# A change to a kernel

A Trainium2 kernel in raw Bass. Each change is traced through the code before it is run; then its result is given, and at the end why.

## The inputs

From the reference program:

~~~python
D_MODEL = 1024
BATCH = 1
SEQ = 256
DEPTH = 4
DEC_BATCH = 1
DEC_SEQ = 64
PAST_LEN = 128
CHUNK = 64
N_MIXERS = 3
N_A = (DEPTH + 2) // 3
N_B = (DEPTH + 1) // 3
N_C = DEPTH // 3
NORM_EPS = 1e-6
ROPE_THETA = 500000.0
Q_BLOCK = 128
A_HEADS = 16
A_HEAD_DIM = 64
A_KV_HEADS = 2
A_ROT = A_HEAD_DIM // 4
IDX_HEADS = 8
IDX_DIM = 64
IDX_ROT = IDX_DIM // 4
TOPK_MAX = 256
A_O_Q = A_HEADS * A_HEAD_DIM
A_O_K = A_O_Q + A_KV_HEADS * A_HEAD_DIM
A_O_V = A_O_K + A_KV_HEADS * A_HEAD_DIM
A_O_QI = A_O_V + IDX_HEADS * IDX_DIM
A_O_KI = A_O_QI + IDX_DIM
A_IN = A_O_KI + IDX_HEADS
B_HEAD_DIM = 64
B_HEADS = D_MODEL // B_HEAD_DIM
B_DECAY_LORA = 64
B_ICL_LORA = 64
B_GATE_LORA = 128
B_GN_EPS = 64e-5
C_HEADS = 16
C_NOPE = 64
C_ROPE = 32
C_V = 64
C_Q_RANK = 512
C_KV_RANK = 256
C_IN = C_Q_RANK + C_KV_RANK + C_ROPE
D_FF = 2816
CONV_W = 3
kernel_name = 'hybrid_dsa_rwkv7_mla_convffn_step'
F32 = jnp.float32
~~~

The reference program's inputs, by name, type and shape:

~~~text
x_prompt: float32 [1, 256, 1024]
x_sample: float32 [1, 64, 1024]
cache_a_k: float32 [2, 1, 128, 2, 64]
cache_a_v: float32 [2, 1, 128, 2, 64]
cache_a_idx: float32 [2, 1, 128, 64]
state_b_wkv: float32 [1, 1, 16, 64, 64]
state_b_shift: float32 [1, 1, 1024]
cache_c_latent: float32 [1, 1, 128, 256]
cache_c_rope: float32 [1, 1, 128, 32]
state_ffn_conv: float32 [4, 1, 2, 5632]
n_mix: float32 [4, 1024]
n_ffn: float32 [4, 1024]
n_final: float32 [1024]
a_w_in: float32 [2, 1024, 1864]
a_w_out: float32 [2, 1024, 1024]
b_mu: float32 [1, 6, 1024]
b_w_rkv: float32 [1, 3, 1024, 1024]
b_w0: float32 [1, 1024]
b_w1: float32 [1, 1024, 64]
b_w2: float32 [1, 64, 1024]
b_a0: float32 [1, 1024]
b_a1: float32 [1, 1024, 64]
b_a2: float32 [1, 64, 1024]
b_g1: float32 [1, 1024, 128]
b_g2: float32 [1, 128, 1024]
b_k_k: float32 [1, 1024]
b_k_a: float32 [1, 1024]
b_r_k: float32 [1, 16, 64]
b_ln_w: float32 [1, 1024]
b_ln_b: float32 [1, 1024]
b_w_out: float32 [1, 1024, 1024]
c_w_in: float32 [1, 1024, 800]
c_g_q: float32 [1, 512]
c_g_kv: float32 [1, 256]
c_w_uq: float32 [1, 512, 1536]
c_w_ukv: float32 [1, 256, 2048]
c_w_out: float32 [1, 1024, 1024]
f_w_up: float32 [4, 1024, 5632]
f_w_conv: float32 [4, 3, 5632]
f_b_conv: float32 [4, 5632]
f_w_down: float32 [4, 2816, 1024]
~~~

## The kernel

This version passes the check below. Parts that the changes do not touch are left out, as marked.

~~~python
from contextlib import ExitStack
import numpy as np
import concourse.bass as bass
from concourse import mybir
F32 = mybir.dt.float32
F32R = mybir.dt.float32r
ALU = mybir.AluOpType
ACT = mybir.ActivationFunctionType
D, KD = 1024, 8
SEQ, DEC, PAST = 256, 64, 128
T = DEC + SEQ
KEYS = PAST + T
DEPTH, DFF = 4, 2816
NF = DFF // 128
TG = T + 2
EPS = 1e-6
PAIRS = 8
# ... lines 18 to 23 stand in the diff
        ("n_final", 8), ("b_mu", 48), ("b_w0", 8), ("b_a0", 8), ("b_k_k", 8), ("b_k_a", 8), ("b_r_k", 8),
        ("b_ln_w", 8), ("b_ln_b", 8), ("state_b_shift", 8), ("c_g_q", 4), ("c_g_kv", 2)]
VOFF, _n = {}, 0
for _name, _rows in VECS:
# ... lines 28 to 31 left out
CONSTS = [("ident", 128), ("ones", 128), ("eps", 4), ("headsum", 128), ("pairsum", 32), ("pairfan", 128), ("place", 96),
# ... lines 33 to 41 left out
def constants():
    c = np.zeros((128, NCONST), np.float32)
    def put(name, a):
        o, w = COFF[name]
        c[:a.shape[0], o:o + w] = a
# ... lines 47 to 77 left out
    cos, sin = tables(16)
# ... lines 79 to 84 left out
    cos, sin = tables(32)
# ... lines 86 to 95 left out
    put("off1", np.where(in1, 0.0, OFF))
    r, s = (np.arange(128) % 64)[:, None], np.arange(64)[None, :]
    sub = (r // 16) == (s // 16)
    put("m_diag", (sub & (s < r)).astype(np.float32))
    put("m_off", (~sub & (s < r)).astype(np.float32))
    put("mt_diag", (sub & (r < s)).astype(np.float32))
    put("mt_strict", (r < s).astype(np.float32))
    put("mt_incl", (r <= s).astype(np.float32))
    put("eye", (r == s).astype(np.float32))
# ... lines 105 to 111 stand in the diff
SWAP_C = list(range(16, 32)) + list(range(16))
def vectors(inputs):
    rows = np.concatenate([inputs[name].reshape(-1, 128) for name, _ in VECS])
    return np.ascontiguousarray(np.pad(rows, ((0, 128 * VGROUPS - NVEC), (0, 0))).T)
# ... lines 116 to 118 left out
        self.layer = None
UNITS = ((0, 128), (128, 384), (384, 512), (512, 768), (768, 960))
def build(nc, i_, o_):
    slabs, first_slab = [], {}
    def begin(key):
        first_slab[key] = len(slabs)
# ... lines 125 to 131 left out
    for layer in range(DEPTH):
        mixer, inst = layer % 3, layer // 3
# ... lines 134 to 173 left out
    N = len(slabs)
# ... lines 175 to 180 left out
    with ExitStack() as ctx:
# ... lines 182 to 193 left out
        def sem(name):
# ... lines 195 to 197 left out
        V = sb("V", [128, VGROUPS * 128])
# ... lines 199 to 226 left out
        def C(name, rows=128):
            o, w = COFF[name]
            return con[0:rows, o:o + w]
# ... lines 230 to 242 left out
        OH = take("OH", [128, KD, T], F32R)
        OL = take("OL", [128, KD, T], F32R)
# ... lines 245 to 248 left out
        rsum = take("rsum", [128, 3, 8])
        PT = take("PT", [128, 1024])
        qraw = take("qraw", [128, 2, T])
        qcos = take("qcos", [128, 2, T])
# ... lines 253 to 268 left out
        relu = take("relu", [128, 2, 576])
        SC = take("SC", [128, 576])
        SW = take("SW", [128, 576])
        MK = take("MK", [128, 576])
        top8 = take("top8", [128, 3, 8])
        LS3 = take("LS3", [128, 960])
        def slot(q):
            return q % PAIRS % 3
        def LS(q):
            third = LS3m if q // PAIRS == 1 else LS3
            return third[:, :] if slot(q) == 2 else LS2[:, slot(q), :]
        QD = take("QD", [128, PAIRS, T])
        cosr = take("cosr", [128, T])
        sinr = take("sinr", [128, T])
# ... lines 283 to 290 left out
        CQ = take("CQ", [128, 6, T])
# ... lines 292 to 294 left out
        LATH, LATL = (take(nm, [128, 2, KEYS], F32R) for nm in ("LATH", "LATL"))
# ... lines 296 to 299 left out
        LW, R = AR[:, 0, :, :], AR[:, 1, :, :]
        MX = LW
        K = take("K", [128, KD, T])
        A = take("A", [128, KD, T])
        VV = take("VV", [128, KD, T])
# ... lines 305 to 326 left out
        JJ = [at(f"JJ{par}", [128, 2, PAIRS, 2 * CHUNK], F32, spots[par][0]) for par in range(2)]
        KBt = [at(f"KBt{par}", [128, 2, PAIRS, CHUNK], F32, spots[par][1]) for par in range(2)]
        UV = [at(f"UV{par}", [128, 2, PAIRS, CHUNK], F32, spots[par][1] + 2 * PART_B) for par in range(2)]
        KB = at("KB", [128, PAIRS, 2 * CHUNK], F32, x_at + PART_B)
        SSi = chunk_parts("SSi", sq_at)
        RH, X1, DT, Z0, Z1 = (chunk_parts(nm, over + PART_B * z) for z, nm in enumerate(("RH", "X1", "DT", "Z0", "Z1")))
        HT = chunk_parts("HT", x_at)
# ... lines 334 to 341 left out
        psum = [ctx.enter_context(nc.psum_tensor(f"bank{b}", [128, 512], F32)) for b in range(8)]
        w_raw = [sem("w_raw0"), sem("w_raw1")]
        (w_hi, w_lo, mm_done, con_in, con_rest, vec_in, x_in, cache_in, stored) = map(
            sem, "w_hi w_lo mm_done con_in con_rest vec_in x_in cache_in stored".split())
        (xt_ready, x_done, sq_done, ssq_done, ms_done, rms_done, xn_done) = map(
            sem, "xt_ready x_done sq_done ssq_done ms_done rms_done xn_done".split())
# ... lines 348 to 355 stand in the diff
        (swap_done, dve_c, act_c, pool_c, pads_set, y_turned, y_copied, xh_done, rstd_done, u_raw, cosr_done, rows_scaled) = map(
            sem, "swap_done dve_c act_c pool_c pads_set y_turned y_copied xh_done rstd_done u_raw cosr_done rows_scaled".split())
        NORMS = [("in", 8)]
        for layer in range(DEPTH):
# ... lines 360 to 362 left out
        norm_base = np.cumsum([0] + [n for _, n in NORMS]).tolist()
        norm_of, k_ = {}, 1
        for layer in range(DEPTH):
# ... lines 366 to 385 left out
        for layer in range(DEPTH):
# ... lines 387 to 442 left out
        def q_bank(t):
            return t % 2 if t >= 9 else 2 * (t % 2)
# ... lines 445 to 448 left out
        def _(sp):
# ... lines 450 to 472 left out
            while n < N:
                s = slabs[n]
                if s.kind == "up":
                    layer = s.layer
                    w = i_["f_w_up"][layer]
                    with sp.Fori(0, NF // 2) as i:
                        for j in range(2):
                            wait_free(i * 2 + (n + j))
                            dst = raw[(n + j) % 2][:, 0:2048].rearrange("p (k w) -> p k w", w=256)
# ... lines 482 to 503 left out
        R0, E0, Q0, ROWS_BEFORE = {}, {}, {}, {}
        r_, e_, q_, w_ = 0, 0, 0, 0
        for layer in range(DEPTH):
# ... lines 507 to 518 left out
        def _(pool):
            chain = Chain(pool, pool_c)
            stores = [0]
            def store(dst, src):
                pool.dma_start(dst, src).then_inc(stored, 16)
                stores[0] += 1
            pool.dma_start(V[:, :], i_["vec"]).then_inc(vec_in, 16)
            def squares(j, n_tiles=8):
                for k in range(n_tiles):
# ... lines 528 to 533 left out
                    else:
                        pool.wait_ge(ssq_done, c - 1)
                        pool.tensor_tensor(ssq[:, :], ssq[:, :], sq[:, (c - 1) % 2, :], ALU.add).then_inc(ssq_done, 1)
            squares(0)
            def split_lo(n, first, end):
                pool.wait_ge(w_hi, n + 1)
                pool.wait_ge(w_lo, n)
                w_ = slabs[n].kt * slabs[n].w // 4
                for part in range(first, end):
                    c_ = slice(w_ * part, w_ * part + w_)
                    ins = pool.tensor_tensor(lo[n % 2][:, c_], raw[n % 2][:, c_], hi[n % 2][:, c_].bitcast(F32), ALU.subtract)
                if end == 4:
                    ins.then_inc(w_lo, 1)
            def rope(q, t_count, cos, sin, dst, rows=128):
                pool.wait_ge(tile_evac, t_count)
                if q >= 2:
                    pool.wait_ge(rope_done, q - 1)
                c_, s_ = qcos[0:rows, q % 2, :], qsin[0:rows, q % 2, :]
                pool.tensor_tensor(c_, qraw[0:rows, q % 2, :], cos, ALU.mult).then_inc(cos_done, 1)
                pool.wait_ge(swap_done, q + 1)
                chain(pool.tensor_tensor(s_, s_, sin, ALU.mult))
                pool.wait_ge(cos_done, q + 1)
                pool.tensor_tensor(dst, c_, s_, ALU.add).then_inc(rope_done, 1)
            def ffn(layer):
                F0 = NF * layer
                st = V[:, VOFF["state_ffn_conv"] + layer * 88:VOFF["state_ffn_conv"] + layer * 88 + 88].rearrange(
# ... lines 560 to 588 left out
            def pool_rwkv(layer):
# ... lines 590 to 614 left out
                def state_out(name, src, s_):
                    dst = o_[name][0, 0].rearrange("(q e) i j -> e i q j", e=2)
# ... lines 617 to 638 left out
            def pool_mla(layer):
                E, Rb, Q = E0[layer], R0[layer], Q0[layer]
# ... lines 641 to 654 left out
                for z, (c, n_) in enumerate(TILES):
                    pool.wait_ge(rows_out, ROWS_BEFORE[layer] + z + 1)
# ... lines 657 to 659 left out
                for h in range(16):
                    if h >= 4:
                        pool.wait_ge(qk_done, Q + h // 2 - 1)
                    rope(Rb + 1 + h, E + 31 + h + 1, C("cos_c", 96), C("sin_c", 96), QT[0:96, (h // 2) % 2, h % 2, :], 96)
            for layer in range(DEPTH):
                mixer, inst = layer % 3, layer // 3
                if mixer == 0:
                    if inst:
                        pool.wait_ge(x_done, 8 * xs_of[norm_of[layer, "mix"]] + 8)
                    for dup in range(2):
                        for g in range(2):
                            pool.dma_start(ck[:, g, dup, :], i_["cache_a_k"][inst, 0, :, g, :]).then_inc(cache_in, 16)
                        pool.dma_start(ci[:, dup, :], i_["cache_a_idx"][inst, 0]).then_inc(cache_in, 16)
                    pool.dma_start(Vc[:, :], i_["cache_a_v"][inst, 0].rearrange("p g d -> p (g d)")).then_inc(cache_in, 16)
                    pool.wait_ge(rstd_done, norm_of[layer, "mix"] + 1)
                    pool.wait_ge(con_rest, 16)
                    pool.tensor_tensor(cosr[:, :], C("cos_a"), rstd[:, :], ALU.mult)
                    pool.tensor_tensor(sinr[:, :], C("sin_a"), rstd[:, :], ALU.mult).then_inc(cosr_done, 1)
                    pool.wait_ge(cosr_done, inst + 1)
                    new = slice(PAST, KEYS)
                    dsts = [KT[:, 0, new], KT[:, 1, new], KIT[:, new], QIT[:, 0, :], QIT[:, 1, :], QIT[:, 2, :], QIT[:, 3, :]]
                    for r_, t_ in enumerate(A_ROPE[:9 - 2]):
                        rope(R0[layer] + r_, E0[layer] + t_ + 1, cosr[:, :], sinr[:, :], dsts[r_])
                    for z, (c, n_) in enumerate(TILES):
                        pool.wait_ge(rows_out, ROWS_BEFORE[layer] + z + 1)
                        if z == 0:
                            dst = [o_[q][inst, 0] for q in ("a_k_sample", "a_v_sample", "a_idx_sample")]
                        else:
                            dst = [o_[q][inst, 0, 128 * (z - 1):128 * z] for q in ("a_k_prompt", "a_v_prompt", "a_idx_prompt")]
# ... lines 689 to 704 stand in the diff
                    squares(norm_of[layer, "ffn"])
                else:
                    pool_mla(layer)
                    squares(norm_of[layer, "ffn"])
                ffn(layer)
                pool.wait_ge(ust_copied, layer + 1)
                for z, name in enumerate(("ffn_sample", "ffn_prompt")):
# ... lines 712 to 716 left out
        def _(pe):
            ident, ones = C("ident"), C("ones")
            def ready(n):
                pe.wait_ge(w_lo, n + 1)
# ... lines 721 to 723 left out
            def product(out, n, c0, xh, xl, m=128, start=True, stop=True, before=None, first=0, end=None):
                wh, wl = parts(n)
                kt = slabs[n].kt
                for k in range(first, end or kt):
# ... lines 728 to 732 left out
                    last = pe.matmul(out, b, xh(k), start=False, stop=(stop and k == kt - 1))
                if end is None:
                    last.then_inc(mm_done, 1)
# ... lines 736 to 745 left out
            for k in range(KD):
                if k >= 4:
                    pe.wait_ge(x_done, k - 3)
                for z, (c, n_) in enumerate(TILES):
                    last = turn(psum[2 + k % 4][:, c:c + n_], xin[0:n_, z, k * 128:(k + 1) * 128])
                last.then_inc(xt_ready, 1)
            def qk(q, qt, kt_of, kdim):
# ... lines 753 to 758 left out
                for e in range(2):
                    last = pe.matmul(psum[5][64 * e:64 * e + 64, 0:192], qt(e)[:, 0:64], kt_of(e)[:, 0:192], start=True, stop=True)
# ... lines 761 to 774 left out
            def values(q, vals):
# ... lines 776 to 789 left out
                for e in range(2):
                    vs = vals(e)[1]
                    last = pe.matmul(outs[e][:, 0:64], vs, PT[0:64, 896 + 64 * e:960 + 64 * e], start=False, stop=True,
                                     skip_group_check=True)
                last.then_inc(pv_done, 1)
            def out_begun(layer, p):
                s0, last = first_slab[layer, "out"], Q0[layer] + PAIRS
                m, end = (0, 5) if p == 5 else (1, 6)
                pe.wait_ge(max_done, last)
                pe.wait_ge(ol_done, Q0[layer] + end)
                ready(s0)
                product(psum[4 + m][:, 0:T], s0, 128 * m, lambda k: OH[:, k, :], lambda k: OL[:, k, :], end=end)
            def attention_out(layer):
                s0, q = first_slab[layer, "out"], Q0[layer]
                xb = 8 * xs_of[norm_of[layer, "ffn"]]
                for m in range(KD):
                    n = s0 + m // 2
                    if m % 2 == 0:
                        ready(n)
                    if m >= 2:
                        pe.wait_ge(x_done, xb + m - 1)
                    product(psum[4 + m % 2][:, 0:T], n, 128 * (m % 2), lambda k: OH[:, k, :], lambda k: OL[:, k, :],
                            before=(lambda k: pe.wait_ge(ol_done, q + k + 1)) if m == 0 else None, first=(5, 6, 0)[min(m, 2)])
            def mixer_out(layer, xh, xl, wait):
                s0 = first_slab[layer, "out"]
                xb = 8 * xs_of[norm_of[layer, "ffn"]]
                wait()
                for m in range(KD):
                    n = s0 + m // 2
                    if m % 2 == 0:
                        ready(n)
                    if m >= 2:
                        pe.wait_ge(x_done, xb + m - 1)
                    product(psum[4 + m % 2][:, 0:T], n, 128 * (m % 2), xh, xl)
            def ffn(layer):
                F0 = NF * layer
                u0, d0 = first_slab[layer, "up"], first_slab[layer, "down"]
# ... lines 827 to 846 left out
                last = norm_next(layer) == norm_final
# ... lines 848 to 855 left out
                def down(m, j):
                    for half in range(2):
                        if half == 0:
                            pe.wait_ge(x_done, m + (xb - 1))
                        down_half(m * 2 + (d0 + half + 1), d0 + 2 * j + half, j, half)
                        if half == 0 and last:
                            rows_turn(m - 1)
# ... lines 863 to 959 left out
            def pe_rwkv(layer):
# ... lines 961 to 1098 left out
                def state_and_rows(c):
# ... lines 1100 to 1114 left out
                    for q in range(PAIRS):
                        for e, r_ in enumerate(HALF):
                            last = pe.matmul(out[r_, col(q)], JJ[par][:, e, q, 64:128], UV[par][:, e, q, :], start=(c == 1), stop=True,
# ... lines 1118 to 1191 left out
            def pe_mla(layer):
                s0, jn = first_slab[layer, "mix"], norm_of[layer, "mix"]
                E, Rb, Q = E0[layer], R0[layer], Q0[layer]
# ... lines 1195 to 1225 left out
                for j in range(2):
# ... lines 1227 to 1229 left out
                    for st, c in enumerate((0, 128, 192, 320)):
# ... lines 1231 to 1233 left out
                        for k in range(2):
# ... lines 1235 to 1237 left out
                            last = pe.matmul(b[:, 0:512], LATL[:, k, c:c + 128], vh, start=False, stop=(k == 1))
# ... lines 1239 to 1243 left out
                    for h in range(8):
                        e_ = 11 + 12 * j + h
                        pe.wait_ge(tile_evac, E + e_ - 1)
                        product(psum[0 if e_ % 2 == 0 else 2][:, 0:KEYS], n, 128 * h, lambda k: LATH[:, k, :], lambda k: LATL[:, k, :])
                def project(h):
                    n = s0 + 5 + h // 4
                    ready(n)
                    pe.wait_ge(tile_evac, E + 31 + max(h - 1, 0))
# ... lines 1252 to 1256 left out
                def pair_qk(p):
                    pe.wait_ge(rope_done, Rb + 1 + 2 * p + 2)
                    if p == 0:
                        pe.wait_ge(kc_rope, 1)
                        pe.wait_ge(mla_cached, 1)
                        pe.wait_ge(rows_out, ROWS_BEFORE[layer] + 3)
# ... lines 1263 to 1270 left out
                for p in range(PAIRS):
                    if p + 2 < PAIRS:
                        pair_qk(p + 2)
                    turn_probs(Q + p)
                    def vals(e):
                        c = slice(64 * (2 * p + e), 64 * (2 * p + e) + 64)
                        return VC[:, 0, c], VC[0:64, 1, c], VC[:, 2, c], VC[:, 3, c]
                    values(Q + p, vals)
# ... lines 1279 to 1287 stand in the diff
        @block.scalar
        def _(act):
            chain = Chain(act, act_c)
            def split_hi(n, n_expr=None, raw_count=None):
                s_ = slabs[n]
                act.wait_ge(w_raw[n % 2], raw_after[n] if raw_count is None else raw_count)
                if n_expr is None:
                    if n >= 2:
                        act.wait_ge(mm_done, done_after[n - 2])
                else:
                    act.wait_ge(mm_done, n_expr)
                w_ = s_.kt * s_.w
                act.activation(hi[n % 2][:, 0:w_], raw[n % 2][:, 0:w_], ACT.Copy).then_inc(w_hi, 1)
# ... lines 1301 to 1309 left out
            def root(j):
                act.wait_ge(ms_done, j + 1)
                n_ = 128.0 * NORMS[j][1]
                act.activation(rms[:, :], psum[7][:, 0:T], ACT.Sqrt, bias=eps_col, scale=1.0 / n_).then_inc(rms_done, 1)
            eps_col = C("eps")[:, 0:1]
            act.wait_ge(con_in, 16)
            for k in range(KD):
                act.wait_ge(xt_ready, k + 1)
                act.copy(xT[:, k, :], psum[2 + k % 4][:, 0:T]).then_inc(x_done, 1)
# ... lines 1319 to 1321 left out
            def exps(q):
                act.wait_ge(max_done, q + 1)
                for u, (a, b) in enumerate(UNITS):
                    ins = act.activation(LS(q)[:, a:b], LS(q)[:, a:b], ACT.Exp, scale=-1.0,
                                         bias=negmax[:, slot(q), u:u + 1], accum_out=sums[:, slot(q), u:u + 1])
                ins.then_inc(exp_done, 1)
            def pt_copy(q):
                act.wait_ge(pt_turned, q + 1)
                if q:
                    act.wait_ge(pv_done, q)
                act.copy(PT[:, 512:896], psum[7][:, 0:384])
                act.copy(PT[0:64, 896:1024], psum[7][0:64, 384:512]).then_inc(pt_act, 1)
# ... lines 1334 to 1344 stand in the diff
                F0 = NF * layer
                u0, d0 = first_slab[layer, "up"], first_slab[layer, "down"]
                jn = norm_next(layer)
                act.wait_ge(pads_set, layer + 1)
# ... lines 1349 to 1352 left out
                split_hi(u0 + 1)
                root(norm_of[layer, "ffn"])
                def step(f, j, n_later, raw_count, mm_free, first, tile0):
# ... lines 1356 to 1368 left out
                    w_ = VOFF["f_w_conv"] + (layer * 3 + 2) * 44
                    b_ = VOFF["f_b_conv"] + layer * 44
                    for h in range(2):
                        ins = act.activation(conv[:, j, h, :], upad[:, j, h, 2:TG + 2], ACT.Identity,
                                             scale=V[:, bass.ds(f + (w_ + NF * h), 1)], bias=V[:, bass.ds(f + (b_ + NF * h), 1)])
# ... lines 1374 to 1388 left out
                last = jn == norm_final
                def rows_copy(m, j):
                    act.wait_ge(y_turned, m + 1)
                    c_ = bass.ds(m * 128, 128)
                    act.copy(yrows[0:64, 0, c_], psum[j][0:64, 0:128])
                    act.copy(yrows[:, 1:3, c_], psum[j][:, 128:384].rearrange("p (z q) -> p z q", z=2)).then_inc(y_copied, 1)
# ... lines 1395 to 1401 stand in the diff
                    act.wait_ge(ssq_done, c - 1)
                    act.activation(sq[:, (norm_base[jn] + k) % 2, :], xT[:, bass.ds(m, 1), :].rearrange("p o n -> p (o n)"), ACT.Square).then_inc(sq_done, 1)
                    if last and not isinstance(m, int):
                        rows_copy(m + -1, 1 - k % 2)
                split_hi(d0 + 3)
                down(0, 0, None, None, None)
# ... lines 1408 to 1410 left out
                act.copy(uout[0:88, :, :], psum[6][0:88, 0:256].rearrange("p (z q) -> p z q", z=2)).then_inc(ust_copied, 1)
                down(1, 1, None, None, None)
                if last:
                    rows_copy(0, 0)
                with act.Fori(1, KD // 2 - 1) as i:
                    for j in range(2):
# ... lines 1417 to 1427 stand in the diff
                    act.wait_ge(row_scale, 1)
                    act.wait_ge(y_copied, KD - 1)
                    act.activation(yrows[:, 2, 0:896], yrows[:, 2, 0:896], ACT.Copy, scale=yscale[:, 5:6]).then_inc(y_tail_scaled, 1)
                    act.wait_ge(y_turned, KD)
                    act.activation(yrows[:, 2, 896:D], psum[3][:, 256:384], ACT.Copy, scale=yscale[:, 5:6]).then_inc(y_tail_scaled, 1)
                elif jn not in LATE:
                    root(jn)
            def dsa(layer):
                inst, s0 = layer // 3, first_slab[layer, "mix"]
                E, Rb, Q = E0[layer], R0[layer], Q0[layer]
                firsts = {0: 0, 3: 1, 5: 2, 7: 3, 11: 5, 13: 6}
                done = done_after[s0 - 1] if s0 else 0
                def evac(t):
                    if t in firsts:
                        split_hi(s0 + firsts[t] + 1)
                    if t == 0:
                        root(norm_of[layer, "mix"])
                    act.wait_ge(mm_done, done + t + 1)
                    if t == 2:
                        dst = WIf[:, :]
                    elif t == 4:
                        dst = VTf[:, :]
                    else:
                        r = Rb + A_ROPE.index(t)
                        if r >= 2:
# ... lines 1453 to 1459 stand in the diff
                    act.wait_ge(rows_turned, ROWS_BEFORE[layer] + z + 1)
                    b = psum[(6, 7, 4)[z]]
                    act.copy(Ko[0:n_, z, :], b[0:n_, 0:128])
                    act.copy(Vt[0:n_, z, :], b[0:n_, 128:256])
                    act.copy(KIo[0:n_, z, :], b[0:n_, 256:320])
                    act.copy(WI[0:n_, z, :], b[0:n_, 440:448]).then_inc(rows_out, 1)
                split_hi(s0 + 5)
                for h in range(8):
                    act.wait_ge(dots_done, 8 * inst + h + 1)
                    if h >= 2:
                        act.wait_ge(score_done, 8 * inst + h - 1)
# ... lines 1471 to 1478 stand in the diff
                evac(16)
                for p in range(PAIRS):
                    pt_copy(Q + p)
# ... lines 1482 to 1490 stand in the diff
                split_hi(s0 + 1)
                def high(j, k):
                    act.wait_ge(mix_raw, KD * j + k + 1)
                    act.copy((XH, XH2, XH)[j][:, k, :], xn[:, k % 2, :]).then_inc(mix_hi, 1)
                def highs(j, first, end):
                    for k in range(first, end):
                        high(j, k)
                def middle(a):
                    r_ = (slice(0, 64), slice(64, 128), slice(0, 128))[a]
# ... lines 1500 to 1502 left out
                def lora_rows(m):
                    for a in range(3):
                        act.wait_ge(lora_out, 3 * m + a + 1)
                        ps = psum[(2, 5)[m % 2] + a][:, 0:T]
                        if a < 2:
                            act.activation((LW, A)[a][:, m, :], ps, ACT.Sigmoid, bias=vcol(("b_w0", "b_a0")[a], m)).then_inc(lora_evac, 1)
                        else:
                            act.copy(G[:, m, :], ps).then_inc(lora_evac, 1)
                def tile(i):
                    act.wait_ge(mm_done, done + i + 1)
                    act.copy((K, R, VV)[i // 8][:, i % 8, :], psum[i % 2][:, 0:T]).then_inc(rkv_evac, 1)
                def key_squares(m):
# ... lines 1515 to 1517 left out
                    act.activation(sq[:, m % 2, :], K[:, m, :], ACT.Square, scale=vcol("b_k_k", m)).then_inc(kk_sq, 1)
# ... lines 1519 to 1521 left out
                def key_gain(m):
                    if m >= 2:
                        act.wait_ge(keys_done, m - 1)
                    act.activation(sq[:, m % 2, :], A[:, m, :], ACT.Identity, scale=vcol("b_k_a", m), bias=onemka[:, m:m + 1]).then_inc(gain_done, 1)
# ... lines 1526 to 1597 left out
                def evac(name, c, dst):
                    act.wait_ge(rec_pe, PE_AT[name, c])
                    act.copy(dst[:, :, :], bank(name, c)).then_inc(rec_act, 1)
# ... lines 1601 to 1655 left out
            def act_mla(layer):
                s0 = first_slab[layer, "mix"]
                E, Rb, Q = E0[layer], R0[layer], Q0[layer]
                done = done_after[s0 - 1]
                nq, nkv = norm_of[layer, "cq"], norm_of[layer, "ckv"]
                def evac(e_, dst, rows, cols_, b):
                    act.wait_ge(mm_done, done + e_ + 1)
                    act.copy(dst, psum[b][0:rows, 0:cols_]).then_inc(tile_evac, 1)
# ... lines 1664 to 1676 left out
                def rows_copy():
                    for z, (c, n_) in enumerate(TILES):
                        act.wait_ge(rows_turned, ROWS_BEFORE[layer] + z + 1)
                        b = psum[(7, 6, 4)[z]]
                        act.copy(lato[0:n_, z, :], b[0:n_, 0:256])
                        act.copy(ropeo[0:n_, z, :], b[0:n_, 256:352]).then_inc(rows_out, 1)
                    act.wait_ge(rstd_done, nkv + 1)
                    root(nq)
# ... lines 1685 to 1694 left out
                def head(h):
                    r = Rb + 1 + h
                    act.wait_ge(swap_done, r - 1)
                    act.wait_ge(cos_done, r - 1)
                    evac(31 + h, qraw[0:96, r % 2, :], 96, T, h % 2)
# ... lines 1700 to 1725 left out
        def _(dve):
            chain = Chain(dve, dve_c)
            def split_lo(n, count=None):
                s_ = slabs[n]
                dve.wait_ge(w_hi, n + 1 if count is None else count)
                w_ = s_.kt * s_.w
                dve.tensor_tensor(lo[n % 2][:, 0:w_], raw[n % 2][:, 0:w_], hi[n % 2][:, 0:w_].bitcast(F32),
                                  ALU.subtract).then_inc(w_lo, 1)
# ... lines 1734 to 1752 left out
            def swap(q, t_count, mask, rows=128):
                dve.wait_ge(tile_evac, t_count)
                if q >= 2:
                    dve.wait_ge(rope_done, q - 1)
                dve.stream_shuffle(qsin[0:rows, q % 2, :], qraw[0:rows, q % 2, :], mask).then_inc(swap_done, 1)
            def maxima(q, masks, scale):
                dve.wait_ge(qk_done, q + 1)
                if q % PAIRS >= 3:
                    dve.wait_ge(pt_turned, q - 2)
                elif q:
                    dve.wait_ge(pt_turned, q // PAIRS * PAIRS)
                src = [psum[3][:, 0:128], psum[3][:, 128:384], psum[4][:, 0:128], psum[4][:, 128:384], psum[5][:, 0:192]]
                for u, (a, b) in enumerate(UNITS):
                    ins = dve.tensor_tensor_reduce(LS(q)[:, a:b], src[u], masks[u], -scale, 3.0e38, ALU.add, ALU.min,
                                                   negmax[:, slot(q), u:u + 1])
                ins.then_inc(max_done, 1)
# ... lines 1769 to 1780 stand in the diff
                    dve.wait_ge(pv_done, q)
                dve.tensor_copy(PT[:, 0:512], psum[6][:, 0:512]).then_inc(pt_dve, 1)
# ... lines 1783 to 1792 stand in the diff
                    x_parts(norm_of[layer, "ffn"], m)
            def ffn(layer):
                F0 = NF * layer
                u0, d0 = first_slab[layer, "up"], first_slab[layer, "down"]
# ... lines 1797 to 1807 left out
                def step(f, j, n_later, hi_count, first):
# ... lines 1809 to 1813 left out
                    for tap in (1, 0):
                        w_ = VOFF["f_w_conv"] + (layer * 3 + tap) * 44
                        for h in range(2):
                            if tap == 0:
                                dve.wait_ge(ffn_step, (f + F0) * 6 + 1 + h)
                            dve.scalar_tensor_tensor(out=conv[:, j, h, :], in0=upad[:, j, h, tap:tap + TG],
                                                     scalar=V[:, bass.ds(f + (w_ + NF * h), 1)], in1=conv[:, j, h, :],
                                                     op0=ALU.mult, op1=ALU.add).then_inc(ffn_step, 1)
# ... lines 1822 to 1831 left out
                def down(m, k, hi_count, mm_count):
                    for half in range(2):
                        n = d0 + 2 * k + half + 1
                        if n > d0 + 3 and n < N:
                            split_lo(n, hi_count and hi_count(half))
                    dve.wait_ge(mm_done, mm_count)
                    x = xT[:, bass.ds(m, 1), :].rearrange("p o n -> p (o n)")
                    ps = psum[4 + k % 2]
                    dve.tensor_tensor(x[:, 0:64], x[:, 0:64], ps[:, 0:64], ALU.add)
                    dve.tensor_tensor(x[:, 64:T], x[:, 64:T], ps[:, 66:TG], ALU.add).then_inc(x_done, 1)
                    if jn in LATE:
                        x_parts(jn, None, m)
                    if jn == norm_final:
                        if not (isinstance(m, int) and m < 2):
                            dve.wait_ge(y_turned, m + -1)
                        dve.wait_ge(x_done, m + (8 * xs_of[jn] + 1))
                        g_ = V[:, bass.ds(m + VOFF["n_final"], 1)]
                        dve.tensor_scalar(XG[:, k % 2, :], x, g_, None, ALU.mult).then_inc(xn_done, 1)
# ... lines 1850 to 1858 left out
            def dsa(layer):
                inst, s0 = layer // 3, first_slab[layer, "mix"]
                E, Rb, Q = E0[layer], R0[layer], Q0[layer]
                lo_at = {0: 1, 2: 2, 3: 3, 5: 4}
                for r in range(7):
                    if r in lo_at:
                        split_lo(s0 + lo_at[r])
                    if r == 0:
                        scale_of(norm_of[layer, "mix"])
                    if r == 4:
                        dve.wait_ge(tile_evac, E + 5)
                        dve.tensor_tensor(WIf[:, :], WIf[:, :], rstd[:, :], ALU.mult)
                        dve.tensor_tensor(VTf[:, :], VTf[:, :], rstd[:, :], ALU.mult).then_inc(rows_scaled, 1)
                    swap(Rb + r, E + A_ROPE[r] + 1, SWAP_A)
# ... lines 1873 to 1878 stand in the diff
                    dve.wait_ge(relu_done, 8 * inst + h + 1)
                    if h:
                        dve.wait_ge(score_done, 8 * inst + h)
# ... lines 1882 to 1889 stand in the diff
                    ins.then_inc(score_done, 1)
                dve.wait_ge(score_done, 8 * inst + 8)
                dve.scalar_tensor_tensor(out=SW[:, 0:128], in0=SC[:, 0:128], scalar=I_SCALE, in1=C("valid0"), op0=ALU.mult, op1=ALU.add)
                dve.scalar_tensor_tensor(out=SW[:, 128:384], in0=SC[:, 128:384], scalar=I_SCALE, in1=C("valid1"), op0=ALU.mult, op1=ALU.add)
                chain(dve.tensor_scalar(SW[0:64, 384:576], SC[0:64, 384:576], I_SCALE, None, ALU.mult))
                for r in range(8):
                    live = parts if r < 6 else parts[:2]
                    for z, n_, a, b in live:
                        ins = dve.max(top8[0:n_, z, :], SW[0:n_, a:b])
# ... lines 1899 to 1930 stand in the diff
                scale_of(j)
                def normed(z):
                    k_ = slice(4 * z, 4 * z + 4)
                    for k in range(4 * z, 4 * z + 4):
                        ins = dve.scalar_tensor_tensor(out=HN[:, k, :], in0=xT[:, k, :], scalar=gain(GAIN[j], k), in1=rstd[:, :],
                                                       op0=ALU.mult, op1=ALU.mult)
                    chain(ins)
                    chain(dve.tensor_tensor(XX[:, k_, 1:T], HN[:, k_, 0:T - 1], HN[:, k_, 1:T], ALU.subtract))
# ... lines 1939 to 1952 left out
                def mix(j, first, end):
# ... lines 1954 to 2131 left out
            def dve_mla(layer):
                s0 = first_slab[layer, "mix"]
                E, Rb, Q = E0[layer], R0[layer], Q0[layer]
# ... lines 2135 to 2148 left out
                for t in range(7):
                    dve.wait_ge(mm_done, done_after[s0 - 1] + t + 1)
                    dst = CQ[:, 4 + t, :] if t < 2 else CQ[:, t - 3, :] if t > 2 else qraw[:, Rb % 2, :]
# ... lines 2152 to 2162 left out
                dve.wait_ge(perm_done, 1)
                dve.tensor_tensor(qsin[0:96, Rb % 2, :], psum[1][0:96, 0:T], C("sin_c", 96), ALU.mult).then_inc(swap_done, 1)
                dve.wait_ge(swap_done, Rb + 1)
                dve.wait_ge(cos_done, Rb + 1)
                dve.tensor_tensor(KPE[:, :], qcos[0:96, Rb % 2, :], qsin[0:96, Rb % 2, :], ALU.add).then_inc(rope_done, 1)
# ... lines 2168 to 2177 left out
                def head(h):
                    swap(Rb + 1 + h, E + 31 + h + 1, SWAP_C, 96)
                head(0)
                split_lo(s0 + 6)
                for h in range(1, 4):
                    head(h)
                masks = [C("off0"), C("off1"), C("off0"), C("off1"), C("zero")]
                maxima(Q, masks, C_SCALE)
                head(4)
                head(5)
                maxima(Q + 1, masks, C_SCALE)
                split_lo(s0 + 7)
                probs(Q)
# ... lines 2191 to 2202 stand in the diff
                    if p in (1, 3):
                        split_lo(s0 + 8 + p // 2)
                mixer_out(layer)
            for layer in range(DEPTH):
# ... lines 2207 to 2227 left out
def kernel(**inputs):
# ... lines 2229 to 2231 left out
    arrays, ins, outs = {}, {}, {}
# ... lines 2233 to 2235 left out
        ins[name] = nc.dram_tensor(f"in_{name}", a.shape, F32, kind="ExternalInput").ap()
    for name, table in (("const", constants()), ("vec", vectors(inputs))):
        arrays[f"in_{name}"] = table
        ins[name] = nc.dram_tensor(f"in_{name}", table.shape, F32, kind="ExternalInput").ap()
    for name, shape in _OUTS:
        outs[name] = nc.dram_tensor(f"out_{name}", shape, F32, kind="ExternalOutput").ap()
# ... lines 2242 to 2244 left out
~~~

## The check

Each version is built for the chip and then run in the instruction-level simulator with its race detector on. The run must end, and the outputs must be finite and agree with the reference within bounds. A version can fail by a data race, a semaphore race, a deadlock, NaN or inf, wrong values, a read of memory that it has not written, or a refusal by the build. The simulator fills memory that was never written with NaN and refuses most reads of bytes that still belong to an earlier tile.

## Change 1, to the kernel above

~~~diff
--- before.py
+++ after.py
@@ -18,6 +18,7 @@
 SLOT = 2304
 CHUNK = 64
 REPLACED, INVALID, OFF = -3.3e38, -2.0e38, -1e30
+MASK_SLOPE = -OFF / 3.0e38
 A_SCALE, I_SCALE, C_SCALE = 64 ** -0.5, 512 ** -0.5, 96 ** -0.5
 DECAY = -float(np.exp(np.float32(-0.5)))
 VECS = [("f_w_conv", 4 * 3 * 44), ("f_b_conv", 4 * 44), ("state_ffn_conv", 4 * 2 * 44), ("n_mix", 32), ("n_ffn", 32),
@@ -105,7 +106,7 @@
     keep = np.ones((128, T), np.float32)
     keep[:, ::CHUNK] = 0.0
     put("scan_keep", keep)
-    put("eps", np.broadcast_to(np.array([EPS, 64e-5, 0.0, OFF], np.float32), (128, 4)))
+    put("eps", np.broadcast_to(np.array([EPS, 64e-5, 0.0, -OFF], np.float32), (128, 4)))
     return c
 DOWN_ORDER = [(0, 0), (1, 0), (0, 1), (1, 1)] + [(m, half) for m in range(2, KD) for half in range(2)]
 SWAP_A = list(range(8, 16)) + list(range(8)) + list(range(16, 32))
@@ -348,8 +349,8 @@
         (u_evac, c2_done, hist_done, ust_done, ffn_step, silu_done, g_done, ust_turned, ust_copied) = map(
             sem, "u_evac c2_done hist_done ust_done ffn_step silu_done g_done ust_turned ust_copied".split())
         (tile_evac, perm_done, cos_done, rope_done, turned, turned_in, rows_out, dots_done, relu_done, score_done,
-         mask_done, mask_copied) = map(sem, ("tile_evac perm_done cos_done rope_done turned turned_in rows_out dots_done "
-                                             "relu_done score_done mask_done mask_copied").split())
+         mask_done, mask_copied, picked) = map(sem, ("tile_evac perm_done cos_done rope_done turned turned_in rows_out dots_done "
+                                             "relu_done score_done mask_done mask_copied picked").split())
         (qk_done, max_done, exp_done, prob_done, pt_turned, pt_act, pt_dve, pv_done, oh_done, ol_done) = map(
             sem, "qk_done max_done exp_done prob_done pt_turned pt_act pt_dve pv_done oh_done ol_done".split())
         rows_turned = sem("rows_turned")
@@ -689,16 +690,18 @@
                         store(dst[0].rearrange("p g d -> p (g d)"), Ko[0:n_, z, :])
                         store(dst[1].rearrange("p g d -> p (g d)"), Vt[0:n_, z, :])
                         store(dst[2], KIo[0:n_, z, :])
-                    split_lo(first_slab[layer, "mix"] + 5, 0, 4)
                     for p in range(PAIRS):
                         rope(R0[layer] + 7 + p, E0[layer] + 9 + p + 1, cosr[:, :], sinr[:, :], QD[:, p, :])
                         if p == 0:
                             split_lo(first_slab[layer, "mix"] + 6, 0, 4)
                         if p == 1:
+                            split_lo(first_slab[layer, "mix"] + 7, 0, 2)
                             pool.wait_ge(mask_done, 2 * inst + 1)
                             pool.dma_start(MK[64:128, 384:576], MK[0:64, 384:576]).then_inc(mask_copied, 16)
-                            split_lo(first_slab[layer, "mix"] + 7, 0, 4)
-                    split_lo(first_slab[layer, "out"], 0, 4)
+                            split_lo(first_slab[layer, "mix"] + 7, 2, 4)
+                    for p in range(2, 6):
+                        pool.wait_ge(prob_done, Q0[layer] + p + 1)
+                        split_lo(first_slab[layer, "out"] + p // 2 - 1, 2 * (p % 2), 2 * (p % 2) + 2)
                     squares(norm_of[layer, "ffn"])
                 elif mixer == 1:
                     pool_rwkv(layer)
@@ -1279,9 +1282,7 @@
                     if p + 4 < PAIRS:
                         project(2 * p + 8)
                         project(2 * p + 9)
-                    if p in (5, 6):
-                        out_begun(layer, p)
-                attention_out(layer)
+                mixer_out(layer, lambda k: OH[:, k, :], lambda k: OL[:, k, :], lambda: pe.wait_ge(ol_done, Q + PAIRS))
             for layer in range(DEPTH):
                 (dsa, pe_rwkv, pe_mla)[layer % 3](layer)
                 ffn(layer)
@@ -1334,11 +1335,11 @@
             def out_hi(q, p):
                 act.wait_ge(pv_done, q + 1)
                 act.copy(OH[:, p, :], psum[2][:, 0:T]).then_inc(oh_done, 1)
-            def mixer_out(layer):
+            def mixer_out(layer, split=0):
                 s0, j = first_slab[layer, "out"], norm_of[layer, "ffn"]
                 xb = 8 * xs_of[j]
                 for m in range(KD):
-                    if m % 2 == 0:
+                    if m % 2 == 0 and m // 2 >= split:
                         split_hi(s0 + m // 2 + 1)
                     square(j, m, xT[:, m, :], lambda: act.wait_ge(x_done, xb + m + 1))
             def ffn(layer):
@@ -1395,7 +1396,7 @@
                 def down(m, k, raw2, mm2, sq_wait):
                     for half in range(2):
                         n = d0 + 2 * k + half + 1
-                        if n > d0 + 3 and n < N:
+                        if n > d0 + 3 and n < N and not (last and n == d0 + 2 * KD - 1):
                             split_hi(n, mm2 and mm2(half), raw2 and raw2(half))
                     c = m + norm_base[jn]
                     act.wait_ge(x_done, m + (xb + 1))
@@ -1417,11 +1418,12 @@
                         down(i * 2 + j, 2 + j,
                              lambda half: (i - 1) * 32 + raw_after[d0 + 2 * (2 + j) + half + 1],
                              lambda half: (i - 1) * 4 + done_after[d0 + 2 * (2 + j) + half - 1], None)
-                for m in (KD - 2, KD - 1):
-                    down(m, m, None, None, None)
-                    if last and m == KD - 2:
-                        rows_copy(KD - 3, 1)
-                        rows_copy(KD - 2, 0)
+                down(KD - 2, KD - 2, None, None, None)
+                if last:
+                    rows_copy(KD - 3, 1)
+                    split_hi(d0 + 2 * KD - 1)
+                    rows_copy(KD - 2, 0)
+                down(KD - 1, KD - 1, None, None, None)
                 if last:
                     act.wait_ge(row_ms, 1)
                     act.activation(yscale[:, 0:3], psum[7][:, 0:3], ACT.Sqrt, bias=eps_col, scale=1.0 / D).then_inc(row_rms, 1)
@@ -1453,7 +1455,7 @@
                             act.wait_ge(swap_done, r - 1)
                             act.wait_ge(cos_done, r - 1)
                         dst = qraw[:, r % 2, :]
-                    act.copy(dst, psum[q_bank(t)][:, 0:T]).then_inc(tile_evac, 1)
+                    act.activation(dst, psum[q_bank(t)][:, 0:T], ACT.Copy, scale=-1.0 if t >= 9 else 1.0).then_inc(tile_evac, 1)
                 for t in range(9):
                     evac(t)
                 for z, (c, n_) in enumerate(TILES):
@@ -1471,8 +1473,14 @@
                     main, samp = DOT_BANKS[h % 4]
                     act.activation(relu[:, h % 2, 0:384], psum[main][:, 0:384], ACT.Relu)
                     act.activation(relu[0:64, h % 2, 384:576], psum[samp][0:64, 0:192], ACT.Relu).then_inc(relu_done, 1)
-                for t in range(9, 15):
+                for t in range(9, 14):
                     evac(t)
+                act.wait_ge(picked, 2 * inst + 1)
+                act.activation(MK[0:64, 384:576], SW[0:64, 384:576], ACT.Relu, bias=C("eps", 64)[:, 3:4], scale=MASK_SLOPE
+                               ).then_inc(mask_done, 1)
+                evac(14)
+                act.wait_ge(picked, 2 * inst + 2)
+                act.activation(MK[:, 0:384], SW[:, 0:384], ACT.Relu, bias=C("eps")[:, 3:4], scale=MASK_SLOPE).then_inc(mask_done, 1)
                 exps(Q)
                 evac(15)
                 exps(Q + 1)
@@ -1482,9 +1490,9 @@
                     if p + 2 < PAIRS:
                         exps(Q + p + 2)
                     out_hi(Q + p, p)
-                    if p == 2:
-                        split_hi(s0 + 8)
-                mixer_out(layer)
+                    if p in (1, 3):
+                        split_hi(s0 + 8 + p // 2)
+                mixer_out(layer, 1)
             def act_rwkv(layer):
                 s0 = first_slab[layer, "mix"]
                 done = done_after[s0 - 1]
@@ -1769,12 +1777,9 @@
             def probs(q):
                 dve.wait_ge(exp_done, q + 1)
                 chain(dve.reciprocal(rsum[:, slot(q), 0:5], sums[:, slot(q), 0:5]))
-                heads = LS(q)[:, 0:768].rearrange("p (e n) -> p e n", e=2)
-                for first, a, b in ((0, 0, 128), (1, 128, 384)):
-                    r_ = rsum[:, slot(q), first:first + 3:2].rearrange("p (e o) -> p e o", o=1).to_broadcast([128, 2, b - a])
-                    dve.tensor_tensor(heads[:, :, a:b], heads[:, :, a:b], r_, ALU.mult)
-                dve.tensor_tensor(LS(q)[:, 768:960], LS(q)[:, 768:960], rsum[:, slot(q), 4:5].to_broadcast([128, 192]), ALU.mult
-                                  ).then_inc(prob_done, 1)
+                for u, (a, b) in enumerate(UNITS):
+                    ins = dve.tensor_scalar(LS(q)[:, a:b], LS(q)[:, a:b], rsum[:, slot(q), u:u + 1], None, ALU.mult)
+                ins.then_inc(prob_done, 1)
             def pt_copy(q):
                 dve.wait_ge(pt_turned, q + 1)
                 if q:
@@ -1783,10 +1788,10 @@
             def out_lo(q, p):
                 dve.wait_ge(oh_done, q + 1)
                 dve.tensor_tensor(OL[:, p, :], psum[2][:, 0:T], OH[:, p, :].bitcast(F32), ALU.subtract).then_inc(ol_done, 1)
-            def mixer_out(layer):
+            def mixer_out(layer, split=0):
                 s0 = first_slab[layer, "out"]
                 for m in range(KD):
-                    if m % 2 == 0:
+                    if m % 2 == 0 and m // 2 >= split:
                         split_lo(s0 + m // 2 + 1)
                     dve.wait_ge(mm_done, done_after[s0 - 1] + m + 1)
                     dve.tensor_tensor(xT[:, m, :], xT[:, m, :], psum[4 + m % 2][:, 0:T], ALU.add).then_inc(x_done, 1)
@@ -1873,6 +1878,7 @@
                 dve.wait_ge(turned, inst + 1)
                 dve.tensor_copy(KT[:, :, 0:PAST], psum[3][:, 0:256].rearrange("p (g n) -> p g n", g=2))
                 dve.tensor_copy(KIT[:, 0:PAST], psum[3][:, 256:384]).then_inc(turned_in, 1)
+                split_lo(s0 + 5)
                 parts = ((0, 128, 0, 128), (1, 128, 128, 384), (2, 64, 384, 576))
                 wi_of = (1, 2, 0)
                 for h in range(8):
@@ -1882,8 +1888,7 @@
                     for z, n_, a, b in parts:
                         w_ = WI[0:n_, wi_of[z], h:h + 1]
                         if h == 0:
-                            ins = dve.scalar_tensor_tensor(out=SC[0:n_, a:b], in0=relu[0:n_, 0, a:b], scalar=w_,
-                                                           in1=C("eps", n_)[:, 2:3].to_broadcast([n_, b - a]), op0=ALU.mult, op1=ALU.add)
+                            ins = dve.tensor_scalar(SC[0:n_, a:b], relu[0:n_, 0, a:b], w_, None, ALU.mult)
                         else:
                             ins = dve.scalar_tensor_tensor(out=SC[0:n_, a:b], in0=relu[0:n_, h % 2, a:b], scalar=w_,
                                                            in1=SC[0:n_, a:b], op0=ALU.mult, op1=ALU.add)
@@ -1899,32 +1904,34 @@
                     chain(ins)
                     for z, n_, a, b in live:
                         ins = dve.match_replace(SW[0:n_, a:b], top8[0:n_, z, :], SW[0:n_, a:b], REPLACED)
-                    chain(ins)
+                    if r == 5:
+                        ins.then_inc(picked, 1)
+                        dve.wait_ge(picked, 2 * inst + 1)
+                    elif r == 7:
+                        ins.then_inc(picked, 1)
+                    else:
+                        chain(ins)
                     if r in (0, 1, 3, 5):
                         swap(Rb + 7 + (r + 1) // 2, E + 10 + (r + 1) // 2, SWAP_A)
-                    if r == 5:
-                        dve.tensor_scalar(MK[0:64, 384:576], SW[0:64, 384:576], -3.0e38, OFF, ALU.is_gt, ALU.mult).then_inc(mask_done, 1)
-                dve.scalar_tensor_tensor(out=MK[:, 0:384], in0=SW[:, 0:384], scalar=-3.0e38, in1=C("eps")[:, 3:4].to_broadcast([128, 384]),
-                                         op0=ALU.is_gt, op1=ALU.mult).then_inc(mask_done, 1)
                 dve.wait_ge(mask_done, 2 * inst + 2)
                 dve.wait_ge(mask_copied, 16 * (inst + 1))
                 masks = [MK[:, 0:128], MK[:, 128:384], MK[:, 0:128], MK[:, 128:384], MK[:, 384:576]]
-                maxima(Q, masks, A_SCALE)
+                maxima(Q, masks, -A_SCALE)
                 swap(Rb + 11, E + 14, SWAP_A)
                 probs(Q)
-                maxima(Q + 1, masks, A_SCALE)
+                maxima(Q + 1, masks, -A_SCALE)
                 swap(Rb + 12, E + 15, SWAP_A)
                 for p in range(PAIRS):
                     if p + 2 < PAIRS:
-                        maxima(Q + p + 2, masks, A_SCALE)
+                        maxima(Q + p + 2, masks, -A_SCALE)
                     pt_copy(Q + p)
                     if p + 1 < PAIRS:
                         probs(Q + p + 1)
                     if p < 2:
                         swap(Rb + 13 + p, E + 16 + p, SWAP_A)
                     out_lo(Q + p, p)
-                dve.wait_ge(w_lo, s0 + 9)
-                mixer_out(layer)
+                dve.wait_ge(w_lo, s0 + 10)
+                mixer_out(layer, 1)
             def dve_rwkv(layer):
                 s0 = first_slab[layer, "mix"]
                 j = norm_of[layer, "mix"]
@@ -2191,12 +2198,12 @@
                 for p in range(PAIRS):
                     if p == 0:
                         dve.wait_ge(stored, 16 * STORES_AT["latent"])
+                    if 2 * p + 7 < 16:
+                        head(2 * p + 6)
+                        head(2 * p + 7)
                     if p + 2 < PAIRS:
                         maxima(Q + p + 2, masks, C_SCALE)
                     pt_copy(Q + p)
-                    if 2 * p + 7 < 16:
-                        head(2 * p + 6)
-                        head(2 * p + 7)
                     if p + 1 < PAIRS:
                         probs(Q + p + 1)
                     out_lo(Q + p, p)
~~~

### Trace

1. The hunks, in order.
- a. `MASK_SLOPE` = 1e30/3e38.
- b. `eps` column 3 becomes +1e30.
- c. New semaphore `picked`.
- d. Pool, dsa: `split_lo(mix+5)` is removed, `mix+7` is cut in halves, and the `out` and `out+1` slabs are split after `prob_done`. Touches `w_hi`, `w_lo`, `lo`.
- e. `pe_mla`: `out_begun` and `attention_out` are replaced by `mixer_out`, waiting on `ol_done >= Q+8`.
- f. ACT `mixer_out` gains `split`.
- g, h. ACT `down`: the last `split_hi` of the last layer moves between two `rows_copy` calls.
- i. ACT evac negates tiles t >= 9.
- j. ACT builds `MK` from `SW` by Relu. Touches `picked`, `mask_done`.
- k. ACT runs `split_hi(s0+8)` at p=1, `split_hi(s0+9)` at p=3, then `mixer_out(layer, 1)`.
- l. `probs` becomes five `tensor_scalar` instructions.
- m. DVE `mixer_out` gains `split`.
- n. DVE takes `split_lo(s0+5)`.
- o. h=0 score by `tensor_scalar`.
- p. DVE increments `picked`, drops the mask writes, uses `-A_SCALE`, waits `w_lo >= s0+10`.
- q. `dve_mla` moves `head` before `maxima`.

2. Values (a, b, i, j, p). Are the logits kept? Before: LS = (s + MK)·(−A), with MK = 0 where picked and −1e30 elsewhere. After: q is negated, the rope is linear, `-scale` = +A, so LS = (−s + MK')·A. With MK' = +1e30 where unpicked this is the same number. A picked entry holds −3.3e38, and −3.3e38·3.33e-9 + 1e30 = −1e29, so Relu gives 0. An ordinary score gives 1e30. INVALID gives 3.3e29, still a mask. `dsts` covers the first 7 ropes, so t = 9..16 feed the eight `QD` tiles only. Bias `C("eps", 64)[:, 3:4]` is an fp32 SBUF column with matching partitions, loaded before `con_in` or `con_rest`, and ACT already uses `eps_col` from it. The values agree.

3. `picked` and `mask_done` (j, p). Layer 0: `picked` reaches 1 at r=5 and 2 at r=7; layer 3 gives 3 and 4, matching `2*inst+1` and `2*inst+2`. The r=5 increment sits on the last `match_replace`, z=2, which writes `SW[0:64, 384:576]`; rounds 6 and 7 touch only columns 0:384. At r=7 one increment closes two instructions, the form `chain(ins)` had. `mask_done` now comes from ACT alone, sample part first, as Pool's wait for `2*inst+1` needs. ACT writes `MK[:, 0:384]` while the DMA copies columns 384:576: disjoint. Layer 3's `MK` write follows `picked` 3, which follows DVE's waits on `exp_done` in layer 0. Whether `MK` and `SW` alias other buffers is decided in lines left out.

4. Can ACT's new waits close a cycle? `evac(13)` has r = Rb+11 and needs `swap_done >= Rb+10`, met by `swap(Rb+9)` at round 3. `swap(Rb+10, E+13)` at round 5 needs evac(12), issued before the `picked` wait. `evac(14)` needs `swap_done >= Rb+11`, also round 5, and `cos_done >= Rb+11` from Pool's rope at p=3, behind `mask_done` 1, which ACT has already issued. `split_lo(mix+7)` needs `split_hi(s0+7)`, issued at t=13 before the `picked` wait. Rounds 6 and 7 wait on nothing from ACT. No cycle forms here.

5. Slab chain (d, k, m, n, p). The passing code has `w_lo >= s0+9` after Pool's `split_lo(out)`, so out = s0+8. New order: DVE splits s0+1..s0+4 (`lo_at` gives 1, 2, 3, 4), then s0+5 behind `w_hi >= s0+6`, which ACT raises at line 1466 before the relu loop. DVE reaches it after `turned`; ACT's `rows_turned` waits need `rows_scaled`, raised earlier by DVE, and ropes, raised by Pool from DVE's earlier swaps. Pool's `split_lo(s0+6)` waits `w_lo >= s0+6`, DVE's increment. Pool p=2,3 does slab s0+8 parts 0:2 and 2:4, p=4,5 does s0+9, ending at `w_lo` = s0+10. With `split=1`, ACT and DVE skip m=0 (s0+9) and keep m=2, 4, 6. Each slab is still split once.

6. `split_hi(s0+9)` at p=3 waits `mm_done >= done_after[s0+7]`, the last q tiles (t=16), evacuated before the loop. `split_hi(s0+8)` at p=1 waits on slab s0+6, earlier still. For n = s0+9, `lo[n % 2]` is rewritten after `w_hi >= s0+10`, behind that same `mm_done` wait. The `w_raw` wait depends on SP's `wait_free`, in lines left out; PE's `out_begun` at p=5 needs `w_lo >= s0+9`, given after `prob_done >= Q+4`, which DVE raises at p=2. That chain runs forward.

7. Does `prob_done` give a semaphore race? It has one incrementer, DVE, and Pool only reads it. `w_hi` stays with ACT; `w_lo` increments are chained by `pool.wait_ge(w_lo, n)` and by DVE's wait for s0+10. For DVE's s0+5, the previous increment is DVE's own. Ordered.

8. `probs` (l). `UNITS` u maps to `rsum` column u, as the strided form did (0,2 for the 128-wide units; 1,3 for the 256-wide; 4). `chain` orders the reciprocal before the pointer read. Hunk o drops only an added zero.

9. `pe_mla` (e). `mixer_out` writes `psum[4]` after `ol_done >= Q+8`, which DVE raises after all its `maxima` reads of banks 3 to 5 and waits on `oh_done`. `mm_done` gets eight increments as before, since `out_begun` passed `end` and incremented nothing. A stronger wait, same counts.

10. `dve_mla` (q). At p=0, `head(6)` waits `tile_evac >= E+38` and `rope_done >= Rb+6`, now before `maxima(Q+2)` and `pt_copy(Q)`. PE's loop projects 2p+8 and 2p+9, so heads 0..7 are projected before it. ACT's order of `head` against `exps` and `pt_copy` is in lines 1700 to 1725, left out. At p=1, `head(9)` needs `project(9)`, at the end of PE's p=0, after `values(Q)`, which needs DVE's `pt_copy(Q)` from p=0, already done. PE's `pair_qk(3)` at p=1 needs heads 6, 7 roped, from p=0. At p=4, `head(15)` needs `project(15)` at PE p=3. Pool's rope h=9 waits `qk_done >= Q+3`, PE p=0. A cycle arises if ACT places `head(2p+6)` or `head(2p+7)` after its `exps(Q+p+2)`; the printed lines show no such order.

11. Last `split_hi` (g, h). n = d0+15 was issued in `down(7)` at half 0 (2·7+0+1) and now precedes `rows_copy(6)`. PE's `down(7)` turns row 6 after a `down_half` that needs slab d0+14 or d0+15; both splits now come before ACT waits on `y_turned` 7. It waits `mm_done` for slab d0+13, PE's m=6, which needs `rows_turn(5)` and at most `y_copied` up to 5. `rows_copy(5)` precedes it. For other layers the order is unchanged.

12. Weighing. No printed line gives a fault. The riskiest new accesses are ACT's reads of `SW`, closed by `act.wait_ge(picked, ...)`, and Pool's late write of `lo`, closed by `pool.wait_ge(w_hi, n + 1)`. The open risks are a deadlock in step 10 and an aliasing race, both resting on lines left out. The forecast is a pass.

Verdict before the run: it passes the check (chance of passing: 72 in 100).

### Result

The version deadlocked.

~~~text
DeadlockException: Deadlock detected!
simulate(): machine quiescent with 7 timeline(s) still parked — deadlock:
  Core 0: ACT waits for PL, PL waits for ACT.
  The program has branches, so an instruction said to be still to come may never run.
  Core 0: ACT is stuck at I-10823 (Activation, kernel.py:1458): cos_done (Sem129) is 9 and must be >= 10. PL I-862 (TensorTensor, kernel.py:553) would add 1, but comes 5 instructions after I-855, where PL is stuck; 37 more instructions would add to it.
  Core 0: PL is stuck at I-855 (DMACopy, kernel.py:700): mask_done (Sem137) is 0 and must be >= 1. ACT I-10825 (Activation, kernel.py:1479) would add 1, but comes 1 instruction after I-10823, where ACT is stuck; 3 more instructions would add to it.
  Core 0: DVE is stuck at I-13413 (EventSemaphore, just before kernel.py:1774): mask_done (Sem137) is 0 and must be >= 2. ACT I-10825 (Activation, kernel.py:1479) would add 1, but comes 1 instruction after I-10823, where ACT is stuck; 3 more instructions would add to it.
  Core 0: PE is stuck at I-2464 (EventSemaphore, just before kernel.py:734): w_lo (Sem103) is 7 and must be >= 8. PL I-859 (TensorTensor, kernel.py:545) would add 1, but comes 3 instructions after I-855, where PL is stuck; 117 more instructions would add to it.
  Core 0: SP is stuck at I-211 (DMACopy, kernel.py:460): w_lo (Sem103) is 7 and must be >= 8. PL I-859 (TensorTensor, kernel.py:545) would add 1, but comes 3 instructions after I-855, where PL is stuck; 117 more instructions would add to it.
~~~

## Trying a fix

ACT waits in the evacuation at kernel.py:1458 for `cos_done` 10 and holds 9. In layer 0, t=13 has r=11, so `evac(13)` needs `cos_done` >= r-1 = 10. Nine ropes are the first seven plus p=0 and p=1; the tenth is Pool's p=2. Pool reaches it only after `pool.wait_ge(mask_done, 2 * inst + 1)` at p=1. `mask_done` is 0, because the change moved its first increment from DVE's round 5 to ACT and placed it after `for t in range(9, 14)`. DVE, PE and SP wait downstream. One repair is to let ACT write the sample mask before `evac(13)`. Moving that one evacuation does so and keeps Pool's DMA early. `evac(12)` needs only `cos_done` 9, and `evac(14)` already follows the sample mask.

~~~diff
--- before.py
+++ after.py
@@ -1474,9 +1474,10 @@
                     act.activation(relu[:, h % 2, 0:384], psum[main][:, 0:384], ACT.Relu)
                     act.activation(relu[0:64, h % 2, 384:576], psum[samp][0:64, 0:192], ACT.Relu).then_inc(relu_done, 1)
-                for t in range(9, 14):
+                for t in range(9, 13):
                     evac(t)
                 act.wait_ge(picked, 2 * inst + 1)
                 act.activation(MK[0:64, 384:576], SW[0:64, 384:576], ACT.Relu, bias=C("eps", 64)[:, 3:4], scale=MASK_SLOPE
                                ).then_inc(mask_done, 1)
+                evac(13)
                 evac(14)
                 act.wait_ge(picked, 2 * inst + 2)
~~~

`picked` 1 needs swaps only through Rb+9, whose tile is t=11, so ACT can raise `mask_done` 1 after `evac(12)`. `evac(13)` then starts with `split_hi(s0 + 7)`, which frees Pool's half split before the mask wait; Pool reaches p=2 and raises `cos_done` 10. Counts are unchanged. The likely remaining danger is a second fault hidden by the first, above all the reordered `head` calls in `dve_mla`, whose ACT partner is left out, or an alias of `MK` or `SW`. Chance of passing: 80 in 100.

The patched version passed the check.

The run confirms the order: with `evac(13)` behind the sample mask, both layers' waits are met. Nothing was run on a chip. The patch cures the cycle and keeps every part of the change. It adds some order: `split_hi(s0 + 7)` and the rest of `evac(13)` now follow the `picked` wait, and Pool's half `split_lo` ahead of the `MK` copy follows that `split_hi`. Moving Pool's mask wait and copy past the rope at p=2 is another place, untested. The guess about `dve_mla` showed no fault.

## Why change 1 failed

The rule is that an engine runs its stream in order, so a wait must not stand ahead of an increment that the wait's own producer needs first. It comes from the two in-order streams of ACT and Pool. Before the change DVE raised `mask_done` at round 5, and what came before it needed only `evac(12)` and ropes up to p=1. Those ropes stand ahead of Pool's wait, and `evac(12)` needs no rope behind it.

The counts hold on every schedule, so a chip would hang too (not run); the Trainium skill, "Debugging Trainium Hangs", lists unsatisfiable semaphore waits as a cause of hangs.

The trace in hindsight. Step 4 asked the right question and checked half of it: "`evac(13)` has r = Rb+11 and needs `swap_done >= Rb+10`, met by `swap(Rb+9)` at round 3." The next line of `evac`, `act.wait_ge(cos_done, r - 1)`, is printed as context in the diff and was not evaluated for t=13.

The same step did evaluate it for `evac(14)`: "from Pool's rope at p=3, behind `mask_done` 1". One tile earlier that is the rope at p=2, also behind the wait at `if p == 1`, while ACT has not yet issued the increment. So "No cycle forms here" is false, as is step 12's "No printed line gives a fault". Step 3 checked the count of `mask_done` but not the position of its new producer. The possible deadlock of step 10 is not the one reported, and the patched version passed with that order of `head` calls unchanged.

To carry over. When a semaphore increment moves to another engine, evaluate with numbers every wait that precedes it in the new engine's stream, and check whether any is fed, directly or through other engines, by an instruction standing behind a wait for that same increment.
